# A change to a kernel

A Trainium2 kernel in Tile. Each change is traced through the code before it is run; then its result is given, and at the end why.

## The inputs

From the reference program:

~~~python
D_MODEL = 1024
BATCH = 1
SEQ = 512
DEPTH = 2
CHUNK = 64
QBLK = 128
POOL_WIDTH = D_MODEL
POOL_GROUPS = 4
POOL_GROUP = POOL_WIDTH // POOL_GROUPS
POOL_WINDOWS = (2, 4, 8, 16)
DIFF_QK_DIM = 128
DIFF_V_DIM = 2 * DIFF_QK_DIM
DIFF_HEADS = D_MODEL // DIFF_V_DIM
DIFF_QK_WIDTH = DIFF_HEADS * 2 * DIFF_QK_DIM
DIFF_V_WIDTH = DIFF_HEADS * DIFF_V_DIM
ROT_DIM = DIFF_QK_DIM // 4
ROPE_THETA = 500000.0
N_BRANCHES = 2
IN_WIDTH = POOL_WIDTH + 2 * DIFF_QK_WIDTH + DIFF_V_WIDTH + N_BRANCHES * D_MODEL
FFN_HIDDEN = -(-8 * D_MODEL // (3 * 256)) * 256
NORM_EPS = 1e-6
HEAD_DIM = 64
BRANCH_WIDTH = D_MODEL
N_BRANCH = 3
SSM_INNER = BRANCH_WIDTH
SSM_HEAD_DIM = 64
SSM_HEADS = SSM_INNER // SSM_HEAD_DIM
SSM_GROUPS = 4
SSM_HEADS_PER_GROUP = SSM_HEADS // SSM_GROUPS
SSM_STATE = 128
SSM_CONV_DIM = SSM_INNER + 2 * SSM_GROUPS * SSM_STATE
CONV_WIDTH = 4
SSD_CHUNK = 128
SWA_HEADS = BRANCH_WIDTH // HEAD_DIM
SWA_KV_HEADS = 4
SWA_GROUP = SWA_HEADS // SWA_KV_HEADS
def setup_inputs(seed=0):
    out = dict(first_inputs(seed))
    for name, value in second_inputs(seed + 1).items():
        if name != "x":
            out[name + "_2"] = value
    return out
def setup_inputs(seed=0):
    import zlib
    import numpy as np
    out = dict(_drawn_inputs(seed))
    spreads = {}
    factors = {'q_norm_g': 5.807,
     'k_norm_g': 5.933,
     'lam_k2': 4.165,
     'subln_g': 4.354,
     'pool_scale': 4.314,
     'norm2_g': 2.721,
     'conv_b_2': 41.787,
     'sinks_2': 64.0,
     'gate_bias_2': 15.19,
     'norm_w_2': 3.75,
     'd_skip_2': 64.0,
     'ssm_norm_w_2': 5.798,
     'f_bias_2': 64.0}
    for name, (base, spread) in spreads.items():
        noise = np.random.default_rng([zlib.crc32(name.encode()), seed]).standard_normal(out[name].shape)
        drawn = base * np.exp(spread * noise) if base else spread * noise
        out[name] = __import__('jax').numpy.asarray(drawn.astype(out[name].dtype))
    for name, factor in factors.items():
        out[name] = (out[name] * factor).astype(out[name].dtype)
    return out
~~~

## The kernel

This version passes the check below. Parts that the changes do not touch are left out, as marked.

~~~python
import math
from contextlib import ExitStack
import numpy as np
import concourse.bass as bass
import concourse.tile as tile
from concourse import mybir
F32 = mybir.dt.float32
F32R = mybir.dt.float32r
BF16 = mybir.dt.bfloat16
AF = mybir.ActivationFunctionType
ALU = mybir.AluOpType
AX = mybir.AxisListType.X
P = 128
S = 512
D = 1024
KT = D // P
TT = S // P
WK = 2
EPS = 1e-6
NEG = -1e30
HID = 2816
FFN_GROUPS = ((0, 8), (8, 8), (16, 6))
# ... lines 23 to 26 left out
    def tables(theta, rot):
        inv = (f(theta) ** (-np.arange(0, rot, 2, dtype=f) / f(rot))).astype(f)
        ang = (tok[:, :, None] * inv[None, None, :]).astype(f)
        return np.cos(ang).astype(f), np.sin(ang).astype(f)
# ... lines 31 to 53 left out
def offsets(parts):
    off, o = {}, 0
    for n, w in parts:
        off[n] = (o, w)
        o += w
    return off, o
CONST_COLS = [("ident", P), ("triones", S), ("c2", 128), ("s2", 128), ("oneh", 16), ("band", 2 * P),
              ("strict", P), ("c1", 64), ("s1", 64), ("inv", 16), ("chunk", S)]
CONST_OFF, CONST_N = offsets(CONST_COLS)
CONST_KEEP = CONST_OFF["strict"][0]
CONST_BLK1 = CONST_OFF["c1"][0]
COL_COLS = [("n1", 16), ("n2", 16), ("nw", 16), ("fin", 8), ("pscale", 16), ("cw", 128), ("cb", 32),
            ("gb", 48), ("qg", 2), ("kg", 2), ("sub", 4), ("ssm", 16), ("lam", 8)]
COL_OFF, COL_N = offsets(COL_COLS)
ROW_COLS = [("qg", 64), ("kg", 64), ("dtf", 64), ("alog", 32), ("dskip", 32), ("sinks", 32)]
ROW_OFF, ROW_N = offsets(ROW_COLS)
def col_arrays(a):
    def cols(v):
        return v.reshape(-1, P).T
# ... lines 73 to 83 left out
def row_arrays(a):
    parts = {
        "qg": a["q_norm_g"][:, :32], "kg": a["k_norm_g"][:, :32],
        "dtf": np.concatenate([a["dt_bias_2"], a["f_bias_2"]], 1),
        "alog": a["a_log_2"], "dskip": a["d_skip_2"], "sinks": a["sinks_2"],
    }
    row = np.concatenate([parts[n].reshape(-1) for n, _ in ROW_COLS])
    return np.ascontiguousarray(np.broadcast_to(row, (P, ROW_N)))
SZ = (2048, 1024, 16, 1024, 256, 256, 1024, 1024, 1024, 1024, 16, 1024, 3072)
XBC, ZA, DT, BQ, BK, BV, BZ, CQ, CK, CV, CF, CZ, GT = (int(v) for v in np.cumsum((0,) + SZ)[:-1])
def pack_weights(plan, a, total):
    out = np.zeros(total, np.float32)
    o = 0
    for name, idx, rows, nr, ranges, width in plan:
        w = a[name][idx]
        dst = out[o:o + P * nr * width].reshape(P, nr, width)
        c = 0
        for (c0, n) in ranges:
            blk = np.concatenate([w[r:r + m, c0:c0 + n] for r, m in rows], 0)
            dst[:, :, c:c + n] = blk.reshape(nr, P, n).transpose(1, 0, 2)
            c += n
        o += P * nr * width
    assert o == total
    return out
W_TOTAL = 2 * (1024 * 6144 + 4 * 256 * 256 + 1024 * 1024 + 1024 * 5632 + 2816 * 1024
               + 1024 * (12832 + 96) + 3 * 1024 * 1024 + 1024 * 1024)
class Kernel:
    def __init__(self, tc, x, wts, consts, colsd, rowsd, out):
        self.tc, self.nc = tc, tc.nc
        self.x_d, self.w_d, self.c_d, self.col_d, self.row_d, self.out_d = x, wts, consts, colsd, rowsd, out
        self.plan, self.woff = [], 0
    def tt(self, out, a, b, op, eng=None):
        (eng or self.nc.vector).tensor_tensor(out, a, b, op=op)
    def mul(self, out, a, b, eng=None):
        self.tt(out, a, b, ALU.mult, eng)
    def add(self, out, a, b, eng=None):
        self.tt(out, a, b, ALU.add, eng)
    def sub(self, out, a, b, eng=None):
        self.tt(out, a, b, ALU.subtract, eng)
    def ts(self, out, a, s1, op0, s2=None, op1=None, eng=None):
        e = eng or self.nc.vector
        if s2 is None:
            e.tensor_scalar(out, a, s1, None, op0=op0)
        else:
            e.tensor_scalar(out, a, s1, s2, op0=op0, op1=op1)
    def stt(self, out, a, s, b, op0, op1):
        self.nc.vector.scalar_tensor_tensor(out, a, s, b, op0=op0, op1=op1)
    def masked(self, out, nm, sc, mask, scale, init=3e38):
        self.nc.vector.tensor_tensor_reduce(out=out, in0=sc, in1=mask, scale=-scale, scalar=init,
                                            op0=ALU.add, op1=ALU.min, accum_out=nm)
    def act(self, out, a, f, **kw):
        self.nc.scalar.activation(out, a, f, **kw)
    def mm(self, out, l, r, start, stop):
        self.nc.tensor.matmul(out, l, r, start=start, stop=stop)
    def tr(self, out, a):
        self.nc.tensor.transpose(out, a, self.ident)
    def rpow(self, out, a):
        n = a.shape[-1]
        self.tt(out, a, self.mhalf[:, :n], ALU.pow, self.nc.gpsimd)
    def col(self, name, i):
        o, _ = COL_OFF[name]
        return self.cols[:, o + i:o + i + 1]
    def row(self, name, i, n):
        o, _ = ROW_OFF[name]
        return self.rows[:, o + i * n:o + (i + 1) * n]
    def cst(self, name):
        o, n = CONST_OFF[name]
        if o >= CONST_BLK1:
            return self.consts1[:, o - CONST_BLK1:o - CONST_BLK1 + n]
        return self.consts[:, o:o + n]
    def split(self, src, scale=None):
        H = self.act_p.tile([P, S], F32R, tag="act", name="aH")
        L = self.act_p.tile([P, S], F32R, tag="act", name="aL")
        self.split_to(H, L, src, scale)
        return H, L
    def split_to(self, H, L, src, scale=None):
        if scale is None:
            self.act(H, src, AF.Copy)
            self.sub(L, src, H.bitcast(F32))
        else:
            self.act(H, src, AF.Copy, scale=scale)
            self.stt(L, src, scale, H.bitcast(F32), ALU.mult, ALU.subtract)
    def wload(self, name, idx, rows, nr, ranges, width):
        n = P * nr * width
        src = self.w_d[self.woff:self.woff + n].rearrange("(p k n) -> p k n", p=P, k=nr)
        self.plan.append((name, idx, rows, nr, ranges, width))
        self.woff += n
        raw = self.wr_p.tile([P, WK, 256], F32, tag="wr", name="wr")
        H = self.wh_p.tile([P, WK, 256], F32R, tag="wH", name="wH")
        L = self.wl_p.tile([P, WK, 256], F32R, tag="wL", name="wL")
        raw, H, L = (t[:, :nr, :width] for t in (raw, H, L))
        self.nc.sync.dma_start(raw, src)
        self.act(H, raw, AF.Copy)
        self.sub(L, raw, H.bitcast(F32))
        return H, L
    def halves(self, name, idx, r0, nk, ranges, width=256):
        k0 = 0
        while k0 < nk:
            n = min(WK, nk - k0)
            if callable(r0):
                rows = [seg for k in range(k0, k0 + n) for seg in r0(k)]
            else:
                rows = [(r0 + k0 * P, n * P)]
            yield k0, n, self.wload(name, idx, rows, n, ranges, width)
            k0 += n
    def proj_b(self, name, idx, ranges, acts, width=256, r0=0):
        nk = len(acts)
        w = list(self.halves(name, idx, r0, nk, ranges, width))
        out = []
        for j in range(width // P):
            ps = self.ps_mm.tile([P, S], F32, tag="mm", name="mmb")
            sl = slice(j * P, (j + 1) * P)
            for k0, n, (H, L) in w:
                for k in range(n):
                    xH, xL = acts[k0 + k]
                    kk = k0 + k
                    self.mm(ps, H[:, k, sl], xH, kk == 0, False)
                    self.mm(ps, H[:, k, sl], xL, False, False)
                    self.mm(ps, L[:, k, sl], xH, False, kk == nk - 1)
            out.append(ps)
        return out
    def proj_a(self, name, idx, ranges, acts):
        nk = len(acts)
        w = self.early or list(self.halves(name, idx, 0, nk, ranges))
        self.early = None
        out = []
        for i in range(2):
            ps = self.ps_mm.tile([P, 2, 256], F32, tag="mm", name="mma")
            for k0, n, (H, L) in w:
                for k in range(n):
                    xH, xL = acts[k0 + k]
                    kk = k0 + k
                    for t in range(2):
                        sl = slice((2 * i + t) * P, (2 * i + t + 1) * P)
                        self.mm(ps[:, t], xH[:, sl], H[:, k, :], kk == 0 and t == 0, False)
                        self.mm(ps[:, t], xL[:, sl], H[:, k, :], False, False)
                        self.mm(ps[:, t], xH[:, sl], L[:, k, :], False, kk == nk - 1 and t == 1)
            out.append(ps)
        return out
    def begin_norm(self, gname, layer, quick=False):
        self.quick = quick
        self.norm = (gname, layer)
        self.xg = []
        self.acc = self.nrm_p.tile([P, S], F32, tag="acc", name="acc")
    def finish_x(self, k, x, need_split=True, store=False):
        gname, layer = self.norm
        if store:
            self.nc.sync.dma_start(self.xs_d[k], x)
        if need_split:
            self.xg.append(self.split(x, self.col(gname, layer * KT + k)))
        if k == 0:
            self.act(self.acc, x, AF.Square)
        else:
            sq = self.nrm_p.tile([P, S], F32, tag="sq", name="sq")
            self.act(sq, x, AF.Square)
            self.add(self.acc, self.acc, sq, None if self.quick else self.nc.gpsimd)
        if k == KT - 1:
            self.finish_norm()
    def finish_norm(self):
        ps = self.ps_tp.tile([P, S], F32, tag="tp", name="ssq")
        for t in range(TT):
            self.mm(ps[:, t:t + 1], self.acc[:, t * P:(t + 1) * P], self.ones[:, :1], True, True)
        ms = self.nrm_p.tile([P, TT], F32, tag="ms", name="ms")
        self.ts(ms, ps[:, :TT], 1.0 / D, ALU.mult, EPS, ALU.add)
        self.rc = self.nrm_p.tile([P, TT], F32, tag="rc", name="rc", bufs=2)
        self.rpow(self.rc, ms)
        self.rh = self.nrm_p.tile([P, TT], F32, tag="rh", name="rh", bufs=2)
        self.ts(self.rh, self.rc, 0.5, ALU.mult)
        dg = self.nrm_p.tile([P, TT, P], F32, tag="sq", name="dg")
        self.mul(dg, self.ident.unsqueeze(1).to_broadcast([P, TT, P]),
                 self.rc.unsqueeze(2).to_broadcast([P, TT, P]))
        pb = self.ps_tp.tile([P, S], F32, tag="tp", name="rB_ps")
        self.mm(pb, self.ones, dg.rearrange("p t c -> p (t c)"), True, True)
        self.rB = self.nrm_p.tile([P, S], F32, tag="rB", name="rB", bufs=2)
        self.act(self.rB, pb, AF.Copy)
    def setup(self, ctx):
        tc, nc = self.tc, self.nc
        pool = lambda n, b, **kw: ctx.enter_context(tc.tile_pool(name=n, bufs=b, **kw))
        cp = pool("const", 1)
        self.cp = cp
        self.act_p = pool("actp", 33)
        self.wr_p, self.wh_p, self.wl_p = pool("wrp", 3), pool("whp", 6), pool("wlp", 6)
        self.nrm_p = pool("nrm", 1)
        self.ps_mm = pool("psmm", 3, space=bass.MemoryType.PSUM)
        self.ps_sc = pool("pssc", 3, space=bass.MemoryType.PSUM)
        self.ps_tp = pool("pstp", 2, space=bass.MemoryType.PSUM)
        self.xs_d = nc.dram_tensor("x_mid", (KT, P, S), F32, kind="Internal").ap()
        self.cols = cp.tile([P, COL_N], F32, name="cols")
        nc.sync.dma_start(self.cols, self.col_d)
        o, n = COL_OFF["pscale"]
        self.ts(self.cols[:, o:o + n], self.cols[:, o:o + n], 0.5, ALU.mult)
    def setup2(self, wp):
        tc, nc, cp = self.tc, self.nc, self.cp
        self.consts1 = wp.tile([P, CONST_N - CONST_BLK1], F32, name="consts1")
        nc.scalar.dma_start(self.consts1, self.c_d[:, CONST_BLK1:])
        self.consts = cp.tile([P, CONST_KEEP], F32, name="consts")
        nc.scalar.dma_start(self.consts, self.c_d[:, :CONST_KEEP])
        self.rows = cp.tile([P, ROW_N], F32, name="rows")
        nc.scalar.dma_start(self.rows, self.row_d)
        self.ident = self.cst("ident")
        self.ones = cp.tile([P, P], F32, name="ones")
        nc.vector.memset(self.ones, 1.0)
        self.mhalf = cp.tile([P, 16], F32, name="mhalf")
        nc.vector.memset(self.mhalf, -0.5)
        self.identb = cp.tile([P, P], BF16, name="identb")
        nc.vector.tensor_copy(self.identb, self.ident)
        self.causal = cp.tile([P, P], BF16, name="causal")
        self.strict = cp.tile([P, P], F32R, name="strictr")
        self.oneh = cp.tile([64, 16], F32R, name="onehr")
        strict = self.wr_p.tile([P, WK, 256], F32, tag="wr", name="strict")[:, 0, :P]
# ... lines 294 to 304 left out
    def layer1(self, l, wp):
        nc = self.nc
        self.wp = wp
        lam_init = 0.8 - 0.6 * math.exp(-0.3 * l)
        lo = COL_OFF["lam"][0] + 4 * l
        pr = wp.tile([P, 2], F32, tag="lpr", name="lpr")
        self.mul(pr, self.cols[:, lo:lo + 4:2], self.cols[:, lo + 1:lo + 4:2])
        pl = self.ps_tp.tile([P, S], F32, tag="tp", name="lam_ps")
        self.mm(pl[:, :2], self.ones, pr, True, True)
        el = wp.tile([P, 2], F32, tag="lel", name="lel")
        self.act(el, pl[:, :2], AF.Exp)
        self.nlam = wp.tile([P, 1], F32, tag="nlam", name="nlam")
        self.ts(self.nlam, el[:, 1:2], el[:, 0:1], ALU.subtract, -lam_init, ALU.add)
        self.rot = {}
        for q in ("qg", "kg"):
            g = self.row(q, l, 32)
            A = wp.tile([P, TT, 2, 16], F32, tag="rA" + q, name="rA")
            B = wp.tile([P, TT, 2, 16], F32, tag="rB" + q, name="rBt")
            gb = g.rearrange("p (u c) -> p u c", u=2)
            for u in range(2):
                gu = gb[:, u].unsqueeze(1).to_broadcast([P, TT, 16])
                go = gb[:, 1 - u].unsqueeze(1).to_broadcast([P, TT, 16])
                c = self.cst("c1").rearrange("p (t c) -> p t c", t=TT)
                s = self.cst("s1").rearrange("p (t c) -> p t c", t=TT)
                self.mul(A[:, :, u], c, gu, nc.gpsimd)
                self.mul(B[:, :, u], s, go, nc.gpsimd)
            self.ts(B[:, :, 0], B[:, :, 0], -1.0, ALU.mult, eng=nc.gpsimd)
            self.rot[q] = (A, B)
        r2 = wp.tile([P, TT], F32, tag="r2", name="r2")
        self.mul(r2, self.rc, self.rc)
        self.ts(r2, r2, 1.0 / 128, ALU.mult)
        self.r2 = r2
        merged, Ts = [], []
        for h in range(4):
            Ts.append(self.attn1(l, h))
            if h:
                merged += self.merge1(l, h - 1, Ts[h - 1])
        merged += self.merge1(l, 3, Ts[3])
        xg_m = merged
        self.begin_norm("n2", l)
        for c in range(4):
            for j, ps in enumerate(self.proj_b("w_out", l, [(c * 256, 256)], xg_m)):
                n = 2 * c + j
                self.add(self.xT[:, n], ps, self.xT[:, n])
                self.finish_x(n, self.xT[:, n])
        hn = self.xg
        rB = self.rB
        for gi, (h0, nh) in enumerate(FFN_GROUPS):
            last = gi == len(FFN_GROUPS) - 1
            hid = []
            for i in range(nh):
                c = (h0 + i) * P
                pg, pu = self.proj_b("w_ffn_in", l, [(c, P), (HID + c, P)], hn)
                t = wp.tile([P, S], F32, tag="g", name="ff_t", bufs=2)
                u = wp.tile([P, S], F32, tag="p0", name="ff_u", bufs=2)
                th = wp.tile([P, S], F32, tag="p1", name="ff_th", bufs=2)
                self.mul(t, pg, rB)
                self.act(th, t, AF.Tanh, scale=0.5)
                self.mul(u, pu, rB)
                self.stt(t, th, 1.0, t, ALU.add, ALU.mult)
                self.stt(u, u, 0.5, t, ALU.mult, ALU.mult)
                hid.append(self.split(u))
            if last:
                self.begin_norm(*(("n1", 1) if l == 0 else ("nw", 0)))
            for c in range(4):
                for j, ps in enumerate(self.proj_b("w_ffn_out", l, [(c * 256, 256)], hid, r0=h0 * P)):
                    n = 2 * c + j
                    self.add(self.xT[:, n], ps, self.xT[:, n])
                    if last:
                        self.finish_x(n, self.xT[:, n], store=l == 1)
    def qk1(self, l, h, which):
        wp, nc = self.wp, self.nc
        base = 1024 if which == "qg" else 2048
        ps = self.proj_a("w_in", l, [(base + h * 256, 256)], self.xg)
        ss = wp.tile([P, TT, 2], F32, tag="qss", name="qss", bufs=2)
        for i in range(2):
            sq = wp.tile([P, 4, P], F32, tag="qsq", name="qsq")
# ... lines 382 to 384 left out
        rq = wp.tile([P, TT, 2], F32, tag="rq", name="rq", bufs=2)
# ... lines 386 to 389 left out
        qn = wp.tile([P, TT, 2, P], F32, tag="qn", name="qn", bufs=2)
# ... lines 391 to 395 left out
        A, B = self.rot[which]
        m = wp.tile([P, TT, 2, 32], F32, tag="rm", name="rm")
        n = wp.tile([P, TT, 2, 32], F32, tag="rn", name="rn")
# ... lines 399 to 404 left out
        for c in range(2):
            pt = self.ps_tp.tile([P, S], F32, tag="tp", name="qT_ps")
            for t in range(TT):
                self.tr(pt[:, t * P:(t + 1) * P], qn[:, t, c])
            q = wp.tile([P, S], F32, tag=f"T{which}{c}", name="qT")
            self.act(q, pt, AF.Copy, scale=self.col(which, l))
            outs.append(q)
        return outs
    def attn1(self, l, h):
        wp, nc = self.wp, self.nc
        q = self.qk1(l, h, "qg")
        k = self.qk1(l, h, "kg")
        ps = self.proj_a("w_in", l, [(3072 + h * 256, 256)], self.xg)
        v = wp.tile([P, TT, 256], F32, tag="v", name="v")
        for i in range(2):
            self.mul(v[:, 2 * i:2 * i + 2], ps[i],
                     self.rc[:, 2 * i:2 * i + 2].unsqueeze(2).to_broadcast([P, 2, 256]))
        scale = 128 ** -0.5
        on = wp.tile([P, TT, 256], F32, tag="on", name="on")
        for i in range(TT):
            N = (i + 1) * P
            mx = wp.tile([P, 2], F32, tag="mx", name="mx", bufs=3)
            sm = wp.tile([P, 2], F32, tag="sm", name="sm", bufs=3)
            pt = []
            for c in range(2):
                sc = self.ps_sc.tile([P, S], F32, tag="sc", name="sc")
                self.mm(sc[:, :N], q[c][:, i * P:N], k[c][:, :N], True, True)
                p = wp.tile([P, S], F32, tag=f"p{c}", name="p", bufs=2)
                self.masked(p[:, :N], mx[:, c:c + 1], sc[:, :N], self.cst("chunk")[:, S - N:], scale)
                self.act(p[:, :N], p[:, :N], AF.Exp, bias=mx[:, c:c + 1], scale=-1.0, accum_out=sm[:, c:c + 1])
                pt.append(p)
            nc.vector.reciprocal(sm, sm)
            self.mul(sm[:, 1:2], sm[:, 1:2], self.nlam)
            self.ts(pt[0][:, :N], pt[0][:, :N], sm[:, 0:1], ALU.mult)
            self.stt(pt[0][:, :N], pt[1][:, :N], sm[:, 1:2], pt[0][:, :N], ALU.mult, ALU.add)
            tp = self.ps_tp.tile([P, S], F32, tag="tp", name="aT_ps")
            for j in range(i + 1):
                self.tr(tp[:, j * P:(j + 1) * P], pt[0][:, j * P:(j + 1) * P])
            aT = wp.tile([P, S], F32, tag="aT", name="aT", bufs=2)
            if i % 2:
                self.act(aT[:, :N], tp[:, :N], AF.Copy)
            else:
                nc.vector.tensor_copy(aT[:, :N], tp[:, :N])
            av = self.ps_tp.tile([P, S], F32, tag="tp", name="av")
            for j in range(i + 1):
                self.mm(av[:, :256], aT[:, j * P:(j + 1) * P], v[:, j], j == 0, j == i)
            ss = wp.tile([P, 2], F32, tag="oss", name="oss", bufs=2)
            jk = wp.tile([P, 256], F32, tag="ojk", name="ojk")
            self.act(jk, av[:, :256], AF.Square, accum_out=ss[:, 0:1])
            self.ts(ss[:, 0:1], ss[:, 0:1], 1.0 / 256, ALU.mult, EPS, ALU.add)
            self.rpow(ss[:, 1:2], ss[:, 0:1])
            self.act(on[:, i], av[:, :256], AF.Copy, scale=ss[:, 1:2])
        Ts = []
        for j in range(2):
            tp = self.ps_tp.tile([P, S], F32, tag="tp", name="oT_ps")
            for t in range(TT):
                self.tr(tp[:, t * P:(t + 1) * P], on[:, t, j * P:(j + 1) * P])
            T = wp.tile([P, S], F32, tag=f"Ts{j}", name="Ts", bufs=2)
            self.act(T, tp, AF.Copy, scale=self.col("sub", 2 * l + j))
            Ts.append(T)
        return Ts
    def merge1(self, l, h, Ts):
        wp, nc = self.wp, self.nc
        rB = self.rB
        w = 2 << h
        pooled = []
        for j, ps in enumerate(self.proj_b("w_in", l, [(h * 256, 256)], self.xg)):
            u = wp.tile([P, 16 + S], F32, tag="u", name="u", bufs=2)
            nc.gpsimd.memset(u[:, :16], 0.0)
            self.mul(u[:, 16:], ps, rB)
            src = u
            sh = 1
            while sh < w:
                o = wp.tile([P, 16 + S], F32, tag="ws", name="ws", bufs=2)
                lo = 2 * sh - 1
                self.add(o[:, lo:], src[:, lo:], src[:, lo - sh:16 + S - sh], nc.gpsimd)
                src = o
                sh *= 2
            pl = wp.tile([P, S], F32, tag="g", name="pl", bufs=2)
            self.stt(pl, src[:, 16:], 1.0 / w, u[:, 16:], ALU.mult, ALU.subtract)
            self.mul(src[:, 16:16 + w], src[:, 16:16 + w], self.cst("inv")[:, :w], nc.gpsimd)
            self.sub(pl[:, :w], src[:, 16:16 + w], u[:, 16:16 + w], nc.gpsimd)
            pooled.append(self.split(pl))
        Ps = []
        for j, ps in enumerate(self.proj_b("pool_w", (l, h), [(0, 256)], pooled)):
            o = wp.tile([P, S], F32, tag=f"Ps{j}", name="Ps")
            self.act(o, ps, AF.Copy, scale=self.col("pscale", l * KT + 2 * h + j))
            Ps.append(o)
        merged = []
        for base, dst in ((4096, Ps), (5120, Ts)):
            for j, ps in enumerate(self.proj_b("w_in", l, [(base + h * 256, 256)], self.xg)):
                g = wp.tile([P, S], F32, tag="g", name="g", bufs=2)
                self.mul(g, ps, rB)
                self.act(g, g, AF.Tanh, scale=0.5)
                self.stt(dst[j], g, 1.0, dst[j], ALU.add, ALU.mult)
        for j in range(2):
            self.add(Ps[j], Ps[j], Ts[j], nc.gpsimd)
            merged.append(self.split(Ps[j]))
        return merged
    def layer2(self, l, bp):
        tc = self.tc
        self.mg = bp.tile([P, KT, S], F32, tag="mg", name="mg")
        for i, branch in enumerate((self.branch_ssm, self.branch_swa, self.branch_fox)):
            with tc.tile_pool(name=f"br{i}_{l}", bufs=1) as wp:
# ... lines 509 to 511 left out
            for c in (0, 1, 2, 3, 4, 5):
                if c < 4:
                    gate[c] = ([bp.tile([P, S], F32, tag="G", name="G", bufs=4) for _ in range(2)] if i else
                               [self.mg[:, 2 * c], self.mg[:, 2 * c + 1]])
                    self.gates(l, i, c, gate[c])
                if c > 1:
                    self.project(l, i, c - 2, y, gate[c - 2])
        merged = []
        for n in range(KT):
            merged.append(self.split(self.mg[:, n], 0.5))
        self.begin_norm(*(("nw", 1) if l == 0 else ("fin", 0)), quick=l == 1)
        xs = []
        for c in range(4):
            for j, ps in enumerate(self.proj_b("w_out_2", l, [(c * 256, 256)], merged)):
                n = 2 * c + j
                if l == 0:
                    x = bp.tile([P, S], F32, tag="G", name="x", bufs=4)
                else:
                    x = self.act_p.tile([P, S], F32, tag="act", name="x")
                self.nc.sync.dma_start(x, self.xs_d[n])
                xs.append(x)
                self.add(x, ps, x)
                self.finish_x(n, x, need_split=l == 0, store=l == 0)
        return xs
    def branch_ssm(self, l, bp):
        self.steps2(l, bp)
        return [t for g in range(4) for t in self.mamba(l, g)]
    def branch_swa(self, l, bp):
        self.nsink = self.wp.tile([P, 32], F32, tag="nsink", name="nsink")
        o, n = ROW_OFF["sinks"]
        self.ts(self.nsink, self.rows[:, o:o + n], -1.0, ALU.mult)
        self.rope_tables()
        return [t for pr in range(2) for t in self.swa(l, pr)]
    def branch_fox(self, l, bp):
        self.fox_cum(l)
        return [t for g in range(4) for t in self.fox(l, g)]
    def gates(self, l, i, c, dst):
        for j, ps in enumerate(self.proj_b("w_in_2", l, [(GT + i * D + c * 256, 256)], self.xg)):
            self.mul(dst[j], ps, self.rB)
            self.act(dst[j], dst[j], AF.Tanh, scale=0.5, bias=self.col("gb", (l * 3 + i) * KT + 2 * c + j))
    def project(self, l, i, c, y, gate):
        r0 = 0
        if i == 1:
            r0 = lambda k: [((k // 4 * 8 + k % 4) * 64, 64), ((k // 4 * 8 + 4 + k % 4) * 64, 64)]
        for j, ps in enumerate(self.proj_b("w_proj_2", (l, i), [(c * 256, 256)], y, r0=r0)):
            n = 2 * c + j
            self.stt(gate[j], gate[j], 1.0, ps, ALU.add, ALU.mult)
            if i:
                self.add(self.mg[:, n], self.mg[:, n], gate[j], self.nc.gpsimd)
    def steps2(self, l, bp):
        wp, nc = self.wp, self.nc
        ps, = self.proj_b("w_in_2", l, [(DT, 16), (CF, 16)], self.xg, width=P)
        raw = wp.tile([P, S], F32, tag="xs", name="raw", bufs=2)[:32]
        self.mul(raw, ps[:32], self.rB[:32])
        tp = self.ps_tp.tile([P, S], F32, tag="tp", name="dt_ps")
        for t in range(TT):
            nc.tensor.transpose(tp[:, t * 32:(t + 1) * 32], raw[:, t * P:(t + 1) * P], self.ident[:32, :32])
        x = wp.tile([P, TT, 32], F32, tag="dtx", name="dtx")
        self.add(x, tp[:, :128].rearrange("p (t h) -> p t h", t=TT),
                 self.row("dtf", l, 32).unsqueeze(1).to_broadcast([P, TT, 32]))
        u = wp.tile([P, TT, 32], F32, tag="dtu", name="dtu")
        z = wp.tile([P, TT, 32], F32, tag="dtz", name="dtz")
        w = wp.tile([P, TT, 32], F32, tag="dtw", name="dtw")
# ... lines 575 to 584 left out
        dt = wp.tile([P, TT, 16], F32, tag="dt", name="dt")
        self.ts(dt, x[:, :, :16], 0.0, ALU.max)
        self.stt(dt, u[:, :, :16], 2.0, dt, ALU.mult, ALU.add)
        lf = bp.tile([P, TT, 64], F32, tag="lf", name="lf")
# ... lines 589 to 592 left out
        a = wp.tile([P, 16], F32, tag="sa", name="sa")
        self.act(a, self.row("alog", l, 16), AF.Exp)
        ad = wp.tile([P, TT, 16], F32, tag="ad", name="ad")
        self.stt(ad, dt, -1.0, a.unsqueeze(1).to_broadcast([P, TT, 16]), ALU.mult, ALU.mult)
        aH = wp.tile([P, TT, 16], F32R, tag="aH", name="adH")
        aL = wp.tile([P, TT, 16], F32R, tag="aL", name="adL")
        self.split_to(aH, aL, ad)
        tp = self.ps_tp.tile([P, S], F32, tag="tp", name="ecum_ps")
        adf = ad.rearrange("p t h -> p (t h)")
        self.mm(tp[:, :64], self.cst("triones")[:, :P], adf, True, True)
        self.mm(tp[:, 64:128], self.ones, adf, True, True)
        ec = wp.tile([P, 2, TT, 16], F32, tag="ec", name="ec")
        self.act(ec.rearrange("p u t h -> p (u t h)"), tp[:, :128], AF.Exp)
        self.dt, self.aH, self.aL, self.ecum, self.dec, self.lf = dt, aH, aL, ec[:, 0], ec[:, 1], lf
    def conv(self, l, ps, ti, out):
        wp, nc = self.wp, self.nc
        u = wp.tile([P, 4 + S], F32, tag="cu", name="cu", bufs=2)
        nc.gpsimd.memset(u[:, :4], 0.0)
        self.mul(u[:, 4:], ps, self.rB)
        a = wp.tile([P, S], F32, tag="ca", name="ca", bufs=2)
        cw = lambda j: self.col("cw", (l * 4 + j) * 16 + ti)
        self.act(a, u[:, 4:], AF.Identity, scale=cw(3), bias=self.col("cb", l * 16 + ti))
        for j in range(3):
            self.stt(a, u[:, 1 + j:1 + j + S], cw(j), a, ALU.mult, ALU.add)
        self.act(out, a, AF.Tanh)
        self.stt(out, out, 1.0, a, ALU.add, ALU.mult)
    def mamba(self, l, g):
        wp, nc = self.wp, self.nc
        h0 = 4 * g
        dt, rc = self.dt, self.rc
        b4 = lambda v: v.unsqueeze(2).to_broadcast([P, 4, 64])
        xdt = wp.tile([P, TT, 256], F32, tag="xdt", name="xdt", bufs=2)
        y = wp.tile([P, TT, 256], F32, tag="y", name="y", bufs=2)
        pss = self.proj_b("w_in_2", l, [(XBC + g * 256, 256)], self.xg)
        dsk = self.row("dskip", l, 16)
        for j, ps in enumerate(pss):
            xs = wp.tile([P, S], F32, tag="xs", name="xs", bufs=2)
            self.conv(l, ps, 2 * g + j, xs)
            tp = self.ps_tp.tile([P, S], F32, tag="tp", name="xs_ps")
# ... lines 632 to 634 left out
            src = tp.rearrange("p (t h d) -> p t h d", t=TT, h=2)
            sl = slice(j * P, (j + 1) * P)
            self.mul(xdt[:, :, sl].rearrange("p t (h d) -> p t h d", h=2), src,
                     dt[:, :, h:h + 2].unsqueeze(3).to_broadcast([P, TT, 2, 64]))
            self.mul(y[:, :, sl].rearrange("p t (h d) -> p t h d", h=2), src,
                     dsk[:, h:h + 2].unsqueeze(1).unsqueeze(3).to_broadcast([P, TT, 2, 64]))
        pss = self.proj_b("w_in_2", l, [(XBC + 1024 + g * P, P), (XBC + 1536 + g * P, P)], self.xg)
        bmT = wp.tile([P, S], F32, tag="bmT", name="bmT", bufs=2)
        cmT = wp.tile([P, S], F32, tag="cmT", name="cmT", bufs=2)
        self.conv(l, pss[0], 8 + g, bmT)
        self.conv(l, pss[1], 12 + g, cmT)
        tp = self.ps_tp.tile([P, S], F32, tag="tp", name="bm_ps")
        for t in range(TT):
            self.tr(tp[:, t * P:(t + 1) * P], bmT[:, t * P:(t + 1) * P])
        bm = wp.tile([P, TT, P], F32, tag="bm", name="bm", bufs=2)
        self.act(bm.rearrange("p t n -> p (t n)"), tp, AF.Copy)
        z = wp.tile([P, TT, 256], F32, tag="z", name="z", bufs=2)
        for i, ps in enumerate(self.proj_a("w_in_2", l, [(ZA + g * 256, 256)], self.xg)):
            for t in range(2):
                self.act(z[:, 2 * i + t], ps[:, t], AF.Tanh, scale=self.rh[:, 2 * i + t:2 * i + t + 1])
# ... lines 655 to 657 left out
        ss = wp.tile([P, TT, 2], F32, tag="gss", name="gss", bufs=2)
        prev = None
        for c in range(TT):
            cs = slice(c * P, (c + 1) * P)
            Ms = []
            for nm, src in (("MH", self.aH), ("ML", self.aL)):
                M = wp.tile([P, 4, P], F32R, tag=nm, name=nm)
                self.mul(M, tri4, src[:, c, h0:h0 + 4].bitcast(F32).unsqueeze(2).to_broadcast([P, 4, P]), nc.gpsimd)
                Ms.append(M)
            seg = self.ps_sc.tile([P, S], F32, tag="sc", name="seg")
            for i, M in enumerate(Ms):
                self.mm(seg, self.strict, M.rearrange("p h l -> p (h l)"), i == 0, i == 1)
            E = wp.tile([P, 4, P], F32, tag="E", name="E", bufs=2)
            self.act(E.rearrange("p h l -> p (h l)"), seg, AF.Exp)
            cb = self.ps_tp.tile([P, S], F32, tag="tp", name="cb")
            self.mm(cb[:, :P], bmT[:, cs], cmT[:, cs], True, True)
            cbm = wp.tile([P, P], F32, tag="cbm", name="cbm", bufs=2)
            self.mul(cbm, cb[:, :P], tri)
            G = wp.tile([P, 4, P], F32, tag="G", name="G", bufs=2)
            self.mul(G, E, cbm.unsqueeze(1).to_broadcast([P, 4, P]))
            yp = self.ps_sc.tile([P, S], F32, tag="sc", name="yp")
            for h in range(4):
                self.mm(yp[:, h * 64:(h + 1) * 64], G[:, h], xdt[:, c, h * 64:(h + 1) * 64], True, True)
            if c:
                self.mm(yp[:, 256:], cmT[:, cs], prev, True, True)
                yo = wp.tile([P, 256], F32, tag="yo", name="yo", bufs=2)
                self.mul(yo.rearrange("p (h d) -> p h d", h=4), yp[:, 256:].rearrange("p (h d) -> p h d", h=4),
                         b4(self.ecum[:, c, h0:h0 + 4]))
                self.add(y[:, c], y[:, c], yo, nc.gpsimd)
            if c < TT - 1:
                xw = wp.tile([P, 256], F32, tag="xw", name="xw")
                self.mul(xw.rearrange("p (h d) -> p h d", h=4), xdt[:, c].rearrange("p (h d) -> p h d", h=4),
                         E[:, :, P - 1:P].to_broadcast([P, 4, 64]), nc.gpsimd)
                st = self.ps_tp.tile([P, S], F32, tag="tp", name="st")
                self.mm(st[:, :256], bm[:, c], xw, True, True)
                new = wp.tile([P, 256], F32, tag="prev", name="prev", bufs=2)
                if c:
# ... lines 695 to 702 left out
            jk = wp.tile([P, 256], F32, tag="yo", name="jk", bufs=2)
# ... lines 704 to 708 left out
        for j in range(2):
            tp = self.ps_tp.tile([P, S], F32, tag="tp", name="yT_ps")
            for t in range(TT):
                self.tr(tp[:, t * P:(t + 1) * P], y[:, t, j * P:(j + 1) * P])
            out.append(self.split(tp, self.col("ssm", l * KT + 2 * g + j)))
        return out
    def rope_tables(self):
        wp, nc = self.wp, self.nc
        self.rope = []
        for n in ("c2", "s2"):
            t = wp.tile([P, TT, 32], F32, tag="r" + n, name="r" + n)
            self.mul(t, self.cst(n).rearrange("p (t c) -> p t c", t=TT),
                     self.rc.unsqueeze(2).to_broadcast([P, TT, 32]), nc.gpsimd)
            self.rope.append(t)
    def rope_split(self, src, i, nh):
        wp, nc = self.wp, self.nc
        c, s = (t[:, 2 * i:2 * i + 2].unsqueeze(2).to_broadcast([P, 2, nh, 32]) for t in self.rope)
        x1, x2 = src[:, :, :, :32], src[:, :, :, 32:]
        m = [wp.tile([P, 2, 4, 32], F32, tag=f"m{k}", name="m")[:, :, :nh] for k in range(4)]
# ... lines 728 to 731 left out
        qf = wp.tile([P, 2, 4, 64], F32, tag="qf", name="qf")[:, :, :nh]
# ... lines 733 to 735 left out
        qs = wp.tile([P, 2, 4, P], F32, tag="qs", name="qs")[:, :, :nh]
# ... lines 737 to 740 left out
    def swa(self, l, pr):
        wp, nc = self.wp, self.nc
        B1 = [wp.tile([P, S], F32R, tag=f"B1{i}", name="B1") for i in range(2)]
        B2 = [wp.tile([P, S], F32R, tag=f"B2{i}", name="B2") for i in range(2)]
        for b in B2:
            nc.gpsimd.memset(b[64:].bitcast(F32), 0.0)
        v = wp.tile([P, TT, P], F32, tag="v", name="v")
        for i, ps in enumerate(self.proj_a("w_in_2", l, [(BK + pr * P, P), (BV + pr * P, P)], self.xg)):
# ... lines 749 to 751 left out
            tp = self.ps_tp.tile([P, 2, 2, P], F32, tag="tp", name="kT_ps")
# ... lines 753 to 755 left out
            for h in range(2):
                o = slice(i * 256, (i + 1) * 256)
                self.act(B1[h][:64, o], tp[:64, h].rearrange("p t c -> p (t c)"), AF.Copy)
                self.act(B1[h][64:, o], tp[:64, h].rearrange("p t c -> p (t c)"), AF.Copy)
                nc.vector.tensor_copy(B2[h][:64, o], tp[64:, h].rearrange("p t c -> p (t c)"))
        out = []
        for jp in range(2):
            ha, hb = (8 * pr + 2 * jp), (8 * pr + 4 + 2 * jp)
            A = wp.tile([P, 4, S], F32R, tag="A", name="A", bufs=2)
            pss = self.proj_a("w_in_2", l, [(BQ + ha * 64, P), (BQ + hb * 64, P)], self.xg)
            for i, ps in enumerate(pss):
                qs = self.rope_split(ps.rearrange("p t (h d) -> p t h d", h=4), i, 4)
                for hp in range(2):
                    tp = self.ps_tp.tile([P, 2, 2, P], F32, tag="tp", name="qT_ps")
# ... lines 770 to 779 left out
            zr = [(BZ + (h + j) * 64, 64) for j in range(2) for h in (ha, hb)]
            for j, ps in enumerate(self.proj_b("w_in_2", l, zr, self.xg)):
                ws.append(self.silu_b(ps, j))
            ts_ = [wp.tile([P, S], F32, tag=f"t{j}", name="t") for j in range(2)]
            for i in range(TT):
                N = P if i == 0 else 256
                nb = N // P
                k0 = max(i - 1, 0) * P
                pT = []
                for kv in range(2):
                    h0 = 8 * pr + 4 * kv + 2 * jp
                    sc = self.ps_sc.tile([P, 2, 256], F32, tag="sc", name="sc")
                    for j in range(2):
                        lq = A[:, 2 * kv + j, i * P:(i + 1) * P]
                        o = sc[:, j, :N]
                        self.mm(o, lq, B1[kv][:, k0:k0 + N], j == 0, False)
                        self.mm(o, lq, B2[kv][:, k0:k0 + N], False, j == 1)
                    st = wp.tile([P, 3, 2], F32, tag="st", name="st", bufs=4)
                    nm, es, sm = (st[:, k] for k in range(3))
                    sk = self.row("sinks", l, 16)[:, h0:h0 + 2]
                    p = wp.tile([P, 2, 256], F32, tag="p", name="p", bufs=3)
# ... lines 801 to 812 left out
                    tp = self.ps_tp.tile([P, 2, 2, P], F32, tag="tp", name="pT_ps")
# ... lines 814 to 816 left out
                    t = wp.tile([P, 2, 2, P], F32, tag="pT", name="pT", bufs=4)
                    self.act(t[:, :nb], tp[:, :nb], AF.Copy)
                    pT.append(t)
                av = self.ps_tp.tile([P, 2, P], F32, tag="tp", name="av")
                for b in range(nb):
                    for kv in range(2):
                        self.mm(av[64 * kv:64 * kv + 64], v[:, k0 // P + b, 64 * kv:64 * kv + 64],
                                pT[kv][:, b], b == 0, b == nb - 1)
                for j in range(2):
                    o = slice(i * P, (i + 1) * P)
                    self.stt(ts_[j][:, o], av[:, j], 0.5, ws[j][:, o], ALU.mult, ALU.mult)
            for j in range(2):
                out.append(self.split(ts_[j]))
        return out
    def silu_b(self, ps, j):
        wp = self.wp
        zr = wp.tile([P, S], F32, tag=f"w{j}", name="zr", bufs=2)
        th = wp.tile([P, S], F32, tag="th", name="th")
        self.mul(zr, ps, self.rB)
        self.act(th, zr, AF.Tanh, scale=0.5)
        self.stt(zr, th, 1.0, zr, ALU.add, ALU.mult)
        return zr
    def fox_cum(self, l):
        wp, nc = self.wp, self.nc
        ps = self.ps_tp.tile([64, S], F32, tag="tp", name="cum_ps")
        tri = self.cst("triones")
        for t in range(TT):
            self.mm(ps[:, t * P:], self.lf[:, t], tri[:, :S - t * P], t == 0, t == TT - 1)
        hl = wp.tile([64, S], F32R, tag="cumHL", name="cumHL")
        tmp = wp.tile([64, S], F32R, tag="th", name="cumH")
        self.act(tmp, ps, AF.Copy)
        self.act(hl[:32], ps[:32], AF.Copy)
        self.sub(hl[32:], ps[32:], tmp[32:].bitcast(F32))
        self.cum = hl
    def fox_qk(self, l, c):
        wp, nc = self.wp, self.nc
        A, B1, B2 = [], [], []
        for which, ps in zip("qk", self.proj_b("w_in_2", l, [(CQ + c, P), (CK + c, P)], self.xg)):
            t = wp.tile([P, S], F32, tag="t", name="qk")
            tH = wp.tile([P, S], F32R, tag="tH", name="qkH")
            tL = wp.tile([P, S], F32R, tag="tL", name="qkL")
            self.mul(t, ps, self.rB)
            self.split_to(tH, tL, t)
            for h in range(2):
                hs = slice(64 * h, 64 * h + 64)
                def put(tag, lo, hi):
                    d = wp.tile([P, S], F32R, tag=tag, name=tag, bufs=4)
                    nc.sync.dma_start(d[:64].bitcast(F32), lo[hs].bitcast(F32))
                    if hi is None:
                        nc.gpsimd.memset(d[64:].bitcast(F32), 0.0)
                    else:
                        nc.sync.dma_start(d[64:].bitcast(F32), hi[hs].bitcast(F32))
                    return d
                if which == "q":
                    A.append(put("A", tH, tL))
                else:
                    B1.append(put("B1", tH, tH))
                    B2.append(put("B2", tL, None))
        return A, B1, B2
    def fox(self, l, g):
        wp, nc = self.wp, self.nc
        c0 = g * 256
        v = wp.tile([P, TT, 256], F32, tag="v", name="v")
        for i, ps in enumerate(self.proj_a("w_in_2", l, [(CV + c0, 256)], self.xg)):
            self.mul(v[:, 2 * i:2 * i + 2], ps,
                     self.rc[:, 2 * i:2 * i + 2].unsqueeze(2).to_broadcast([P, 2, 256]))
        ws = [self.silu_b(ps, j) for j, ps in enumerate(self.proj_b("w_in_2", l, [(CZ + c0, 256)], self.xg))]
        out = []
        for j in range(2):
            A, B1, B2 = self.fox_qk(l, c0 + j * P)
            CB = []
            for h in range(2):
                hd = 4 * g + 2 * j + h
                cb = self.ps_tp.tile([P, S], F32, tag="tp", name="cumB_ps")
                self.mm(cb, self.oneh[:, hd:hd + 1].to_broadcast([64, P]), self.cum, True, True)
                CB.append(wp.tile([P, S], F32, tag="CB", name="CB", bufs=2))
                self.act(CB[h], cb, AF.Copy)
            y = wp.tile([P, S], F32, tag=f"y{j}", name="y")
            for i in range(TT):
                N = (i + 1) * P
                pTs = []
                for h in range(2):
                    sc = self.ps_sc.tile([P, S], F32, tag="sc", name="sc")
                    lq = A[h][:, i * P:N]
                    self.mm(sc[:, :N], lq, B1[h][:, :N], True, False)
                    self.mm(sc[:, :N], lq, B2[h][:, :N], False, False)
                    self.mm(sc[:, i * P:N], self.identb, self.causal, False, True)
                    st = wp.tile([P, 3], F32, tag="st", name="st", bufs=4)
                    p = wp.tile([P, S], F32, tag="p", name="p", bufs=4)
# ... lines 906 to 909 left out
                    tp = self.ps_tp.tile([P, S], F32, tag="tp", name="pT_ps")
                    for b in range(i + 1):
                        self.tr(tp[:, b * P:(b + 1) * P], p[:, b * P:(b + 1) * P])
                    pT = wp.tile([P, S], F32, tag="pT", name="pT", bufs=4)
                    self.act(pT[:, :N], tp[:, :N], AF.Copy)
                    pTs.append(pT)
                av = self.ps_tp.tile([P, P], F32, tag="tp", name="av")
                for b in range(i + 1):
                    for h in range(2):
                        hh = 2 * j + h
                        self.nc.tensor.matmul(av[64 * h:64 * h + 64], v[:, b, hh * 64:(hh + 1) * 64],
                                              pTs[h][:, b * P:(b + 1) * P], start=b == 0, stop=b == i)
                o = slice(i * P, N)
                self.stt(y[:, o], av, 0.5, ws[j][:, o], ALU.mult, ALU.mult)
            out.append(self.split(y))
        return out
def body(tc, x, wts, consts, colsd, rowsd, out, stop=None):
    k = Kernel(tc, x, wts, consts, colsd, rowsd, out)
    with ExitStack() as ctx:
        k.setup(ctx)
        with tc.tile_pool(name="blk1", bufs=1) as wp:
            k.xT = wp.tile([P, KT, S], F32, name="xT")
            k.begin_norm("n1", 0, quick=True)
            first = k.halves("w_in", 0, 0, KT, [(1024, 256)])
            k.early = []
            for i in range(KT):
                tc.nc.sync.dma_start(k.xT[:, i], x[:, i])
                if i == 1:
                    k.early.append(next(first))
            k.setup2(wp)
            for i in range(KT):
                k.finish_x(i, k.xT[:, i])
                if i % 2 and i > 1:
                    k.early.append(next(first))
            for l in range(2):
                k.layer1(l, wp)
                if stop == l + 1:
                    for i in range(KT):
                        tc.nc.sync.dma_start(out[:, i], k.xT[:, i])
                    return k
        with tc.tile_pool(name="blk2", bufs=1) as bp:
            for l in range(2):
                xs = k.layer2(l, bp)
                if stop == l + 3:
                    for i in range(KT):
                        tc.nc.sync.dma_start(out[:, i], k.xs_d[i] if l == 0 else xs[i])
                    return k
            for i in range(KT):
                k.stt(xs[i], xs[i], k.col("fin", i), k.rB, ALU.mult, ALU.mult)
                tc.nc.sync.dma_start(out[:, i], xs[i])
    return k
def arrays_of(inputs):
    a = {n: np.asarray(v, dtype=np.float32) for n, v in inputs.items()}
    c = const_arrays()
    x = np.ascontiguousarray(a["x"][0].T.reshape(KT, P, S).transpose(1, 0, 2))
    cst = np.ascontiguousarray(np.concatenate([c[n] for n, _ in CONST_COLS], 1))
    return a, {"xt": x, "consts": cst, "cols": col_arrays(a), "rows": row_arrays(a)}
def kernel(**inputs):
    import concourse.bacc as _bacc
    from concourse.bass_utils import run_bass_kernel_spmd as _run
    a, arrays = arrays_of(inputs)
    nc = _bacc.Bacc("TRN2", target_bir_lowering=False, num_devices=1)
    dram = {n: nc.dram_tensor(n, v.shape, F32, kind="ExternalInput").ap() for n, v in arrays.items()}
    wts = nc.dram_tensor("wts", (W_TOTAL,), F32, kind="ExternalInput").ap()
    out = nc.dram_tensor("out", (P, KT, S), F32, kind="ExternalOutput").ap()
    with tile.TileContext(nc, schedule_with_timeline_sim=True) as tc:
        k = body(tc, dram["xt"], wts, dram["consts"], dram["cols"], dram["rows"], out)
    arrays["wts"] = pack_weights(k.plan, a, W_TOTAL)
    r = _run(nc, [arrays], core_ids=[0])
# ... lines 979 to 981 left out
~~~

## The check

Each version is built for the chip and then run in the instruction-level simulator with its race detector on. The run must end, and the outputs must be finite and agree with the reference within bounds. A version can fail by a data race, a semaphore race, a deadlock, NaN or inf, wrong values, a read of memory that it has not written, or a refusal by the build. The simulator fills memory that was never written with NaN and refuses most reads of bytes that still belong to an earlier tile. Tile gives a tile its slot at its first write; tiles of one tag take their slots in the order in which the code first writes them, while other ready work may be reordered; a deadlock over slots is found when the kernel is built.

## Change 1, to the kernel above

~~~diff
--- before.py
+++ after.py
@@ -264,9 +264,9 @@
         self.act_p = pool("actp", 33)
         self.wr_p, self.wh_p, self.wl_p = pool("wrp", 3), pool("whp", 6), pool("wlp", 6)
         self.nrm_p = pool("nrm", 1)
-        self.ps_mm = pool("psmm", 3, space=bass.MemoryType.PSUM)
+        self.ps_mm = pool("psmm", 2, space=bass.MemoryType.PSUM)
         self.ps_sc = pool("pssc", 3, space=bass.MemoryType.PSUM)
-        self.ps_tp = pool("pstp", 2, space=bass.MemoryType.PSUM)
+        self.ps_tp = pool("pstp", 3, space=bass.MemoryType.PSUM)
         self.xs_d = nc.dram_tensor("x_mid", (KT, P, S), F32, kind="Internal").ap()
         self.cols = cp.tile([P, COL_N], F32, name="cols")
         nc.sync.dma_start(self.cols, self.col_d)
~~~

### Trace

1. The diff has one hunk, in `setup`.
   - `self.ps_mm = pool("psmm", 2, ...)`: tag "mm" drops from three slots to two. It serves `mmb` in `proj_b` and `mma` in `proj_a`.
   - `self.ps_tp = pool("pstp", 3, ...)`: tag "tp" rises from two slots to three. It serves transposes, `ssq`, `rB_ps`, `av`, `cb`, `st`, `cum_ps` and others.
   - `ps_sc` stays at three. No shape, index, engine or instruction changes.

2. Space. Every PSUM tile is padded to a bank. The largest printed shapes, `[P, S]`, `[P, 2, 256]` and `[P, 2, 2, P]` in F32, hold 512 × 4 = 2048 bytes, one bank. The total is 2 + 3 + 3 = 8 banks, the same as 3 + 3 + 2. The Trainium skill's PSUM page gives 8 banks per partition, so the pools fit exactly.

3. Does one call need more than two "mm" slots? `proj_b` runs `for j in range(width // P)`: width 256 gives two tiles, and width=P in `steps2` gives one. `proj_a` runs `for i in range(2)`: two tiles. Both return the whole list before any consumer line runs, so two slots are just enough. One slot would have jammed; two do not.

4. Does a caller hold tiles across another projection?
   - `qk1`: `ps` is local; its arithmetic is partly left out, but the name does not leave the function (`outs` holds the SBUF `q`).
   - `attn1`: the `v` loop reads `ps[0]` and `ps[1]` right after the projection, ahead of `merge1`'s projections.
   - `merge1`: each loop's reads are `self.mul(u[:, 16:], ps, rB)`, `self.act(o, ps, ...)` and `self.mul(g, ps, rB)`; no projection is nested inside a loop over `ps`.
   - FFN: `pg, pu` are read by two `mul` lines before the next `i`.
   - `mamba`: `pss` is consumed by `conv` before it is rebound; the second pair goes through `conv` before the `z` projection. Left-out lines 632-634 and 655-657 are not guessed at.
   - `swa`: `pss` goes to `rope_split` before the `zr` projection.
   - `fox`, `fox_qk`, `gates`, `project`, output projections: reads sit directly in the loop.
   No printed holder crosses another projection.

5. Slot order by hand. Projection n writes tiles 0 and 1 into slots a and b. Projection n+1's tile 0 needs a, freed by the reader of tile 0; its tile 1 needs b, freed by the reader of tile 1. Both readers precede projection n+1 in the code. For the FFN, `pg` at i=1 waits for `self.mul(t, pg, rB)` of i=0, and `pu` for `self.mul(u, pu, rB)`. The same holds at middle and last i.

6. Can the wait close a ring through the weight slots? A projection with nk = 8 takes four of six "wH"/"wL" slots; the next may load two more chunks and then waits for the first's matmuls. Those matmuls wait only on "mm" slots freed by earlier readers. The earlier readers write SBUF tiles such as `t`, `u` or "act" tiles, whose slots are unaltered and whose previous users are earlier code. The edges all run backwards in code order, so no cycle forms.

7. "tp" with three slots: a tile now meets a less recent predecessor, so a wait is only weakened in capacity terms. Does a reader depend on stale contents of a bank? `finish_norm` writes columns 0 to 3 and reads `ps[:, :TT]`; `aT` copies `[:, :N]` after transposes 0..i; `av[:, :256]` is fully written; `fox_cum` starts with t=0 over all 512 columns. The partly hidden `swa` transpose lines write their own tile; nothing about them depends on the slot count.

8. Written bits. `proj_a` starts with `kk == 0 and t == 0`, so the t=1 half relies on bits cleared over the whole bank by the t=0 matmul. The PSUM page states that a starting matmul clears its 2 KiB bank over the quadrants written and that matmuls complete in program order. A tile owns its bank alone, so recycling a bank sooner cannot disturb another group.

9. Reuse hazard: could the matmul of projection n+1 overwrite bank a while VectorE still reads it? Slot release depends on all accessors of the old tile, and Tile emits the wait; code indexes no bank by hand.

10. Forecast: the change costs projection overlap but breaks no order. The riskiest new access is projection n+1's first write into the bank of n's tile 0; it is closed by the reader standing before the next projection, as `self.mul(t, pg, rB)` does. The residual doubt is in the hidden lines.

Verdict before the run: it passes the check (chance of passing: 95 in 100).

### Result

The version deadlocked.

~~~text
DeadlockException: Deadlock detected!
Tile G_18977 (needed by I-19053, InstTensorTensor from kernel.py::116) is waiting for a slot of tag 'G' (without tag= or offset=, a tile's tag is its name) of pool 'blk2' (bufs=4); all of that tag's slots are held by G_18817, G_18818, G_18897, G_18898.
Tile mmb_19081 (needed by I-19082, InstMatmult from kernel.py::137) is waiting for a slot of tag 'mm' of pool 'psmm' (bufs=2); all of that tag's slots are held by mmb_19003, mmb_19028.
Tile wH_19150 (needed by I-19153, InstActivation from kernel.py::135) is waiting for a slot of tag 'wH' (without tag= or offset=, a tile's tag is its name) of pool 'whp' (bufs=6); all of that tag's slots are held by wH_19058, wH_19064, wH_19070, wH_19076, wH_19138, wH_19144.
Tile wr_19221 (needed by I-19224, InstDMACopy from kernel.py::175) is waiting for a slot of tag 'wr' (without tag= or offset=, a tile's tag is its name) of pool 'wrp' (bufs=3); all of that tag's slots are held by wr_19149, wr_19155, wr_19215.
If the tiles on a line above must be live at the same time, raise bufs= for their tag or give some of them another tag.
  line 975, in kernel: with tile.TileContext(nc, schedule_with_timeline_sim=True) as tc:
~~~

## Trying a fix

`G_18977` belongs to `gates` at c = 2 in a branch with `i` above 0. The four "G" slots hold the pairs of c = 0 and c = 1, the first pair being read last by `project(0)`, which the code places after `gates(2)`. The projection of `gates(2)` fills both "mm" slots (`mmb_19003`, `mmb_19028`); its `self.mul(dst[j], ps, self.rB)` waits for "G". `project(0)` would free it, but its `mmb_19081` waits for "mm". The third slot, removed by `pool("psmm", 2, ...)`, let it through. The "wH" and "wr" lines are prefetch queued behind. A repair must place the last use of an old pair before the new pair's first write. Swapping the two blocks does so, also at c = 3, without the SBUF of six "G" slots.

~~~diff
--- before.py
+++ after.py
@@ -511,10 +511,10 @@
             gate = {}
             for c in (0, 1, 2, 3, 4, 5):
+                if c > 1:
+                    self.project(l, i, c - 2, y, gate[c - 2])
                 if c < 4:
                     gate[c] = ([bp.tile([P, S], F32, tag="G", name="G", bufs=4) for _ in range(2)] if i else
                                [self.mg[:, 2 * c], self.mg[:, 2 * c + 1]])
                     self.gates(l, i, c, gate[c])
-                if c > 1:
-                    self.project(l, i, c - 2, y, gate[c - 2])
         merged = []
         for n in range(KT):
~~~

At c = 2 and c = 3 the old "G" pair is now consumed before the new pair is written, so both "mm" slots drain through earlier code only. At most four "G" tiles are live, and no space total moves. The weight order changes, but `wload` records the plan and offset together, so packing follows. For `i` = 0 the slices of `mg` are disjoint. The left-out lines and code past the first deadlock are the remaining risk. Chance of passing: 93 in 100.

The patched version passed the check.

The pass confirms that with `project` placed before `gates`, two "mm" and three "tp" slots can be scheduled and the outputs agree; the patched version was not run on a chip. The patch cures the fault and keeps all of change 1. The try's "A repair must" is too strict: the kernel before the change keeps the old order and passes with a third "mm" slot. It gives up one step of lookahead: `gates(2)` and `gates(3)` now queue behind `project(0)` and `project(1)`, also for `i` = 0, where no "G" tile of pool `blk2` is needed.

## Why change 1 failed

The deciding rule comes from the check's text and the message: a tile takes its slot at its first write, so a reader of a PSUM tile cannot run while its own output tile has none. Before change 1, the third "mm" slot carried `project(0)` one tile at a time: each finished tile of pair 0 let one multiply of `gates(2)` run and return a bank. The loop order was never safe without that slot.

On a chip. The build stops while the instructions are being ordered, so no program exists and nothing reaches a chip.

The trace in hindsight. Step 6 failed: "The edges all run backwards in code order". It named `t`, `u` and "act" tiles as the readers' destinations and never counted tag "G", where the edge runs forward. The printed `bufs=4) for _ in range(2)] if i else` and the order of the two calls give six gate tiles wanted over four slots before `project(0)` runs.

Step 3's "two slots are just enough" considers one call alone. In the old loop order two blocked tiles and one of the next projection must coexist, so three are needed; in the patched version two do suffice. The reason given for its "One slot would have jammed" does not carry it: a reader of tile 0, as in `gates`, may run before the matmuls of tile 1.

Step 4 is right that `gates` reads directly in its loop, but takes a read placed early in code as able to run. Step 5 repeats that assumption. Step 10 names it as the closing line and leaves the doubt to the hidden lines, while the lines that decide are printed. The bank sum of step 2 and the four-of-six weight count in step 6 hold.

To carry over. When a change lowers the slots of a PSUM tag, check for every reader of its tiles whether the tile that the reader writes can get a slot, and whether that slot is freed only by later code that itself needs a slot of the same PSUM tag while the blocked tiles hold all of them.
